# A change to a kernel

A Trainium2 kernel in Tile for eight cores. Each change is traced through the code before it is run; then its result is given, and at the end why.

## The inputs

From the reference program:

~~~python
D_MODEL = 1024
BATCH = 1
SEQ = 2048
DEPTH = 2
CTX_LEN = 256
GRID_W = 64
Q_BLOCK = 128
ROPE_THETA = 10000.0
EPS = 1e-6
MLA_HEADS = 6
MLA_Q_RANK = 256
MLA_KV_RANK = 128
MLA_NOPE = 64
MLA_ROPE = 32
MLA_V = 64
MLA_WIDTH = MLA_HEADS * MLA_V
GQA_HEADS = 6
GQA_KV_HEADS = 2
GQA_HEAD_DIM = 64
GQA_WIDTH = GQA_HEADS * GQA_HEAD_DIM
CONV_CH = 256
CONV_K = 31
MIX_WIDTH = MLA_WIDTH + GQA_WIDTH + CONV_CH
L_MLA_KV = 0
L_MLA_KR = L_MLA_KV + MLA_KV_RANK
L_GQA_K = L_MLA_KR + MLA_ROPE
L_GQA_V = L_GQA_K + GQA_KV_HEADS * GQA_HEAD_DIM
KV_COLS = L_GQA_V + GQA_KV_HEADS * GQA_HEAD_DIM
OFF_MLA_Q = 0
OFF_KV = OFF_MLA_Q + MLA_Q_RANK
OFF_GQA_Q = OFF_KV + KV_COLS
OFF_CONV = OFF_GQA_Q + GQA_WIDTH
OFF_GATE = OFF_CONV + 2 * CONV_CH
IN_COLS = OFF_GATE + MIX_WIDTH
kernel_name = "hybrid_mla_gqa_conformer_dit"
_drawn_inputs = setup_float32
def setup_float32(seed: int = 0) -> dict:
    key = jax.random.key(0)
    ks = jax.random.split(key, 24)
    f32 = jnp.float32
    nrm = lambda k, shape, s: jax.random.normal(k, shape, f32) * s
    L, D = DEPTH, D_MODEL
    return {
        'x': nrm(ks[0], (BATCH, SEQ, D), 1.0),
        'c': nrm(ks[1], (BATCH, D), 1.0),
        'ctx': nrm(ks[2], (BATCH, CTX_LEN, D), 1.0),
        'c_ctx': nrm(ks[3], (D,), 1.0),
        'norm_w': 1.0 + nrm(ks[4], (L, D), 0.05),
        'w_mod': nrm(ks[5], (L, D, 3 * D), 0.5 * D ** -0.5),
        'b_mod': nrm(ks[6], (L, 3 * D), 0.02),
        'w_in': nrm(ks[7], (L, D, IN_COLS), D ** -0.5),
        'mla_q_norm': 1.0 + nrm(ks[8], (L, MLA_Q_RANK), 0.05),
        'mla_w_uq': nrm(ks[9], (L, MLA_Q_RANK, MLA_HEADS * (MLA_NOPE + MLA_ROPE)), MLA_Q_RANK ** -0.5),
        'mla_kv_norm': 1.0 + nrm(ks[10], (L, MLA_KV_RANK), 0.05),
        'mla_w_ukv': nrm(ks[11], (L, MLA_KV_RANK, MLA_HEADS * (MLA_NOPE + MLA_V)), MLA_KV_RANK ** -0.5),
        'gqa_q_norm': 1.0 + nrm(ks[12], (L, GQA_HEAD_DIM), 0.05),
        'gqa_k_norm': 1.0 + nrm(ks[13], (L, GQA_HEAD_DIM), 0.05),
        'conv_dw_w': nrm(ks[14], (L, CONV_K, CONV_CH), CONV_K ** -0.5),
        'conv_dw_b': nrm(ks[15], (L, CONV_CH), 0.02),
        'conv_ln_w': 1.0 + nrm(ks[16], (L, CONV_CH), 0.05),
        'conv_ln_b': nrm(ks[17], (L, CONV_CH), 0.02),
        'conv_pw_w': nrm(ks[18], (L, CONV_CH, CONV_CH), CONV_CH ** -0.5),
        'conv_pw_b': nrm(ks[19], (L, CONV_CH), 0.02),
        'w_out': nrm(ks[20], (L, MIX_WIDTH, D), MIX_WIDTH ** -0.5),
        'final_norm_w': 1.0 + nrm(ks[21], (D,), 0.05),
    }
def setup_float32(seed=0):
    import zlib
    import numpy as np
    out = dict(_drawn_inputs(seed))
    spreads = {}
    factors = {'ctx': 8.0,
     'c_ctx': 7.48,
     'norm_w': 8.0,
     'b_mod': 6.087,
     'mla_q_norm': 8.0,
     'mla_w_uq': 4.122,
     'mla_kv_norm': 8.0,
     'gqa_q_norm': 8.0,
     'gqa_k_norm': 8.0,
     'conv_dw_b': 8.0,
     'conv_ln_w': 8.0,
     'conv_ln_b': 8.0,
     'conv_pw_b': 8.0}
    for name, (base, spread) in spreads.items():
        noise = np.random.default_rng([zlib.crc32(name.encode()), seed]).standard_normal(out[name].shape)
        drawn = base * np.exp(spread * noise) if base else spread * noise
        out[name] = __import__('jax').numpy.asarray(drawn.astype(out[name].dtype))
    for name, factor in factors.items():
        out[name] = (out[name] * factor).astype(out[name].dtype)
    return out
def setup_inputs():
    return {k: jnp.asarray(v).astype(jnp.bfloat16) for k, v in setup_float32(0).items()}
~~~

## The kernel

This version passes the check below. Parts that the changes do not touch are left out, as marked.

~~~python
import numpy as np
import concourse.bass as bass
from concourse import mybir
from concourse.masks import make_identity
from concourse.replica_groups import get_cc_xor_peer_info
F32, F16, BF16 = mybir.dt.float32, mybir.dt.float16, mybir.dt.bfloat16
AF, ALU, AX = mybir.ActivationFunctionType, mybir.AluOpType, mybir.AxisListType
ALL = ("core_a", "core_b", "hbm")
GROUPS = [list(range(8))]
EPS = 1e-6
KONE = 64.0
def input_shard_spec():
# ... lines 13 to 36 left out
TILES = [(0, 128), (128, 128), (256, 32)]
def kernel(tc, ins, outs):
    nc = tc.nc
    out = outs[0]
    V, S, P, T, SY = nc.vector, nc.scalar, nc.gpsimd, nc.tensor, nc.sync
    pid = nc.partition_id()
    from contextlib import ExitStack
    es = ExitStack()
    with es:
        cst = es.enter_context(tc.sbuf_pool(name="cst", bufs=1))
        wp = es.enter_context(tc.sbuf_pool(name="wp", bufs=1))
        st = es.enter_context(tc.sbuf_pool(name="st", bufs=2))
        kp = es.enter_context(tc.sbuf_pool(name="kp", bufs=1))
        dr = es.enter_context(tc.tile_pool(name="dr", bufs=1, space=bass.MemoryType.DRAM))
        pp = es.enter_context(tc.psum_pool(name="pp", bufs=2))
        cnt = [0]
        def ps_mm(dtype=F32, free=512):
            cnt[0] += 1
            return pp.tile([128, free], dtype, name=f"mm{cnt[0]}", tag="mm", bufs=3)
        def ps_st():
            cnt[0] += 1
            return pp.tile([128, 512], F32, name=f"st{cnt[0]}", tag="st", bufs=3)
        def ps_o(dtype=F32, free=512):
            cnt[0] += 1
            return pp.tile([128, free], dtype, name=f"po{cnt[0]}", tag="po", bufs=2)
        SLOT = {}
        for nm in ("xhat", "xb0", "xb1", "xb2", "gb0", "gb1"):
# ... lines 64 to 69 stand in the diff
            SLOT[nm] = ("A", 4608, 5)
        def stage():
            t = stile([128, 2048], F16, "stg")
            return [t[:, q * 768:(q + 1) * 768].rearrange("p (h d) -> p h d", h=6) for q in range(2)]
        SLOT["stg"] = SLOT["diag"] = ("big4", 4096, 3)
        def stile(shape, dtype, tag, bufs=None):
            cnt[0] += 1
            if tag in SLOT:
                slot, size, bufs = SLOT[tag]
                es_ = mybir.dt.size(dtype)
                free = int(np.prod(shape[1:]))
                t = st.tile([128, size // es_], dtype, name=f"{tag}{cnt[0]}", tag=slot, bufs=bufs)
                v = t[0:shape[0], 0:free]
                if len(shape) == 3:
                    v = v.rearrange("p (a b) -> p a b", b=shape[2])
                return v
            return st.tile(shape, dtype, name=f"{tag}{cnt[0]}", tag=tag, bufs=bufs)
        id32 = cst.tile([128, 128], F32, name="id32")
        id16 = cst.tile([128, 128], F16, name="id16")
        idb = cst.tile([128, 128], BF16, name="idb")
        make_identity(nc, id32[:])
        V.tensor_copy(id16[:], id32[:])
        V.tensor_copy(idb[:], id32[:])
        mhalf = cst.tile([128, 16], F32, name="mhalf")
        V.memset(mhalf[:], -0.5)
        vecc = cst.tile([16, 128], BF16, name="vecc")
        S.dma_start(out=vecc[0:8, :], in_=ins["c"][:, :].flatten().rearrange("(r p) -> r p", p=128))
        S.dma_start(out=vecc[8:16, :], in_=ins["c_ctx"][:].rearrange("(r p) -> r p", p=128))
        vec = cst.tile([86, 128], BF16, name="vec")
        row = {}
        at = 0
        for nm, n in (("norm_w", 16), ("b_mod", 48), ("mla_q_norm", 4),
# ... lines 102 to 104 left out
            S.dma_start(out=vec[at:at + n, :], in_=flat.rearrange("(r p) -> r p", p=128))
            row[nm] = at
            at += n
        dww = cst.tile([124, 128], BF16, name="dww")
        S.dma_start(out=dww[:], in_=ins["conv_dw_w"][:, :, :].flatten().rearrange("(r p) -> r p", p=128))
        wmt = wp.tile([128, 8, 1024], BF16, name="wmt", tag="w_out", bufs=1)
        wm = [wmt[:].rearrange("p a b -> p (a b)")[:, l * 3072:(l + 1) * 3072].rearrange("p (k n) -> p k n", k=8) for l in range(2)]
        for l in range(2):
            SY.dma_start(out=wm[l], in_=ins["w_mod"][l, :, :].rearrange("(k p) n -> p k n", p=128))
        x = [cst.tile([n, 1024], F32, name=f"x{i}") for i, (o, n) in enumerate(TILES)]
        xb = [stile([n, 1024], BF16, f"xb{i}", bufs=1) for i, (o, n) in enumerate(TILES)]
        SY.dma_start(out=xb[0][:], in_=ins["x"][0, 0:128, :])
        SY.dma_start(out=xb[1][:], in_=ins["x"][0, 128:256, :])
        SY.dma_start(out=xb[2][:], in_=ins["ctx"][0, :, :])
        WG = ((256, 672), (0, 256), (672, 1056), (1056, 1184, 1312, 1440), (1184, 1312, 1440, 1568),
              (1568, 1952), (1952, 2336), (2336, 2592))
        def load_weights(l, gate=None, first=0):
            src = ins["w_in"][l, :, :].rearrange("(k p) n -> p k n", p=128)
            wmap, wv = {}, []
# ... lines 124 to 130 stand in the diff
                    else:
                        w = wp.tile([128, 8, 416], BF16, name=f"w{l}_{gi}", tag="w_in", bufs=3)
                    at_ = 0
                    if gate is not None and gi >= first:
                        V.tensor_copy(w[:, 0, 0:1], gate)
                    for a, b in zip(g[::2], g[1::2]):
                        SY.dma_start(out=w[:, :, at_:at_ + b - a], in_=src[:, :, a:b])
                        wmap[a, b] = (w, at_ - a)
                        at_ += b - a
# ... lines 140 to 145 left out
            uq = wp.tile([128, 2, 576], BF16, name=f"uq{l}", tag="uq", bufs=1)
            SY.dma_start(out=uq[:], in_=ins["mla_w_uq"][l, :, :].rearrange("(k p) n -> p k n", p=128))
            ukv = wp.tile([128, 768], BF16, name=f"ukv{l}", tag="ukv", bufs=1)
            SY.dma_start(out=ukv[:], in_=ins["mla_w_ukv"][l, :, :])
            load_in((1, 2, 3, 4, 5, 6, 7))
            pw = wp.tile([128, 2, 256], BF16, name=f"pw{l}", tag="pw", bufs=2)
            SY.dma_start(out=pw[:], in_=ins["conv_pw_w"][l, :, :].rearrange("(k p) n -> p k n", p=128))
            return get, uq, ukv, pw
        def load_wout(l):
            wo = wp.tile([128, 8, 1024], BF16, name=f"wo{l}", tag="w_out", bufs=1)
            SY.dma_start(out=wo[:], in_=ins["w_out"][l, :, :].rearrange("(k p) n -> p k n", p=128))
# ... lines 157 to 159 left out
        P.dma_start(out=rope[:], in_=rtab[bass.ds(pid * 3, 3), :, :].rearrange("t p f -> p t f"))
# ... lines 161 to 206 left out
        wts = load_weights(0, modR[:, 0, 0:1], 1)
        MB = cst.tile([128, 24, 2, 2], F32, name="MB")
# ... lines 209 to 212 left out
        G = cst.tile([128, 2, 2, 8], F32, name="G")
# ... lines 214 to 218 left out
        def gate_bcast(l, s):
            gb = stile([128, 1024], F32, f"gb{s}", bufs=1)
            for hh in range(2):
                pg = ps_mm()
                for j in range(4):
                    gc = stile([128, 128], F32, "gcol")
                    V.tensor_copy(gc[:], MB[:, 16 + hh * 4 + j, l, s:s + 1].broadcast_to([128, 128]))
                    T.matmul(pg[:, j * 128:(j + 1) * 128], gc[:], id32[:], start=True, stop=True)
                S.copy(gb[:, hh * 512:(hh + 1) * 512], pg[:])
            return gb
        def rstd_of(ss, n, w, scale):
            ms = stile([128, 8], F32, "ms")
            rs = stile([128, 8], F32, "rs", bufs=6)
            P.tensor_scalar(ms[0:n, 0:w], ss, scale, EPS, op0=ALU.mult, op1=ALU.add)
            P.tensor_tensor(rs[0:n, 0:w], ms[0:n, 0:w], mhalf[0:n, 0:w], op=ALU.pow)
            return rs[0:n, 0:w]
        KB = [kp.tile([128, 8, 288], F16, name=f"kb{i}", tag=f"kb{i}", bufs=1) for i in range(6)]
        KCB = [kp.tile([128, 2, 8, 16], F16, name=f"kcb{i}") for i in range(6)]
        def init_kb():
            for i in (0, 1, 4, 2, 5, 3):
                for t in (KCB[i], KB[i]):
                    V.tensor_copy(t[96:128].rearrange("p a b -> p (a b)")[:, 0:1] if t is KB[i] else t[96:128, 0, 0, 0:1],
                                  modR[96:128, 0, 0:1])
                    P.memset(t[96:128], KONE if i < 4 else 0.0)
        kbn = [0, 0]
        negX = [cst.tile([128, 97], F16, name=f"negX{i}") for i in range(4)]
        for z in negX:
            P.memset(z[:], 0.0)
# ... lines 247 to 284 stand in the diff
                gw = gqw[:, j, l, :]
                for i in range(3):
                    V.scalar_tensor_tensor(tab[:, i, 0, :], rope[:, i, 64:128], f, gw, op0=ALU.mult, op1=ALU.mult)
                    sv = rope[:, i, 128:192].rearrange("p (a h f) -> p a h f", a=2, h=2)
                    gv = gw.rearrange("p (a h f) -> p a h f", a=2, h=2)
                    ov = tab[:, i, 1, :].rearrange("p (a h f) -> p a h f", a=2, h=2)
                    for q in range(2):
                        V.scalar_tensor_tensor(ov[:, :, q, :], sv[:, :, q, :], f, gv[:, :, 1 - q, :],
                                               op0=ALU.mult, op1=ALU.mult)
            def do_rope(src, n, nh, d, ct, stb, tag):
# ... lines 295 to 298 left out
                V.tensor_tensor(Av, src, ctb, op=ALU.mult)
                f = d // 4
                sv = src.rearrange("p h (a q f) -> p h a q f", a=2, q=2)
                bv = B[0:n, 0:nh, 0:d].rearrange("p h (a q f) -> p h a q f", a=2, q=2)
                tv = stb.rearrange("p (a q f) -> p a q f", a=2, q=2)
                for q in range(2):
                    V.tensor_tensor(bv[:, :, :, q, :], sv[:, :, :, 1 - q, :],
                                    tv[:, :, q, :].unsqueeze(1).broadcast_to([n, nh, 2, f]), op=ALU.mult)
                V.tensor_tensor(Av, Av, Bv, op=ALU.add)
                return Av
            def inproj(ps, o, n, a, b, k_parts):
                for k in range(8):
# ... lines 311 to 321 stand in the diff
                c32 = stile([128, 2, 128], F32, "c32")
                chi = stile([128, 2, 128], F16, "chi", bufs=3)
                clo = stile([128, 2, 128], F16, "clo", bufs=3) if hilo else None
                for j in range(nk):
                    gcol = VT[:, grow + j:grow + j + 1]
                    V.tensor_scalar(c32[:, j, 0:n], pt[:, j * n:(j + 1) * n], gcol, gscale, op0=ALU.mult, op1=ALU.mult)
                S.copy(chi[:, 0:nk, 0:n], c32[:, 0:nk, 0:n])
                if hilo:
                    V.tensor_tensor(clo[:, 0:nk, 0:n], c32[:, 0:nk, 0:n], chi[:, 0:nk, 0:n], op=ALU.subtract)
                res.extend([chi, clo][0:parts])
                yield
            def split(dst, src, sl, eng=V):
                S.copy(dst[0][sl], src)
                if hilo:
                    eng.tensor_tensor(dst[1][sl], src, dst[0][sl], op=ALU.subtract)
# ... lines 337 to 348 stand in the diff
                        try:
# ... lines 350 to 356 stand in the diff
            P.memset(VS[:, :, :, 64:65], 1.0)
            P.memset(VCt[:, :, 64:65], 1.0)
            def kv_chain(i):
                o, n = TILES[i]
                ps = ps_mm()
                inproj(ps[0:n, 0:416], o, n, 256, 672, parts)
                kv = stile([128, 416], F32, "kv")
                S.copy(kv[0:n, :], ps[0:n, 0:416])
                yield
                sq = stile([128, 416], F32, "sq")
                ss = stile([128, 8], F32, "kss", bufs=3)
                S.activation(sq[0:n, 0:128], kv[0:n, 0:128], AF.Square, accum_out=ss[0:n, 0:1])
                S.activation(sq[0:n, 160:288], kv[0:n, 160:288], AF.Square)
                V.tensor_reduce(ss[0:n, 1:3], sq[0:n, 160:288].rearrange("p (g d) -> p g d", g=2), axis=AX.X, op=ALU.add)
                V.tensor_scalar(ss[0:n, 1:3], ss[0:n, 1:3], 2.0, None, op0=ALU.mult)
                rs = rstd_of(ss[0:n, 0:3], n, 3, 1.0 / 128)
                yield
                ct = []
                yield from normT(kv[0:n, 0:128], n, 1, rs[:, 0:1], row["mla_kv_norm"] + l, 1.0, ct)
                pks = []
                for g in range(2):
                    pk = ps_mm()
                    for q in range(parts):
                        T.matmul(pk[0:n, 0:384], ct[q][:, 0, 0:n], ukv[:, g * 384:(g + 1) * 384], start=(q == 0), stop=(q == parts - 1))
                    pks.append(pk[0:n, 0:384].rearrange("p (h d) -> p h d", h=3))
                vdst = VS[:, i, :, :] if i < 2 else VCt[:]
                stg = stage()
                for g in range(2):
                    split(stg, pks[g][:, :, 0:64], (slice(0, n), slice(g * 3, g * 3 + 3), slice(0, 64)))
                    S.copy(vdst[:, g * 3:g * 3 + 3, 0:64], pks[g][:, :, 64:128])
                P.tensor_copy(vdst[:, 6:8, 0:64], kv[0:n, 288:416].rearrange("p (g d) -> p g d", g=2))
# ... lines 388 to 394 stand in the diff
                    P.memset(stg[q][0:n, 0:2, 64:96], 0.0)
                gk = stile([128, 2, 64], F32, "gk")
                V.tensor_tensor(gk[0:n], kv[0:n, 160:288].rearrange("p (g d) -> p g d", g=2),
                                rs[:, 1:3].unsqueeze(2).broadcast_to([n, 2, 64]), op=ALU.mult)
# ... lines 399 to 424 stand in the diff
                qb = stile([128, 640], F32, "qb")
                for a, b, w0 in ((0, 256, 0), (256, 640, 416)):
                    ps = ps_st()
                    inproj(ps[0:n, 0:b - a], o, n, a + w0, b + w0, parts)
                    S.copy(qb[0:n, a:b], ps[0:n, 0:b - a])
                yield
                sq = stile([128, 640], F32, "sqq", bufs=1)
                ss = stile([128, 8], F32, "kss", bufs=3)
                S.activation(sq[0:n, 0:256], qb[0:n, 0:256], AF.Square, accum_out=ss[0:n, 0:1])
                S.activation(sq[0:n, 256:640], qb[0:n, 256:640], AF.Square)
                V.tensor_reduce(ss[0:n, 1:7], sq[0:n, 256:640].rearrange("p (g d) -> p g d", g=6), axis=AX.X, op=ALU.add)
                V.tensor_scalar(ss[0:n, 1:7], ss[0:n, 1:7], 4.0, None, op0=ALU.mult)
                rs = rstd_of(ss[0:n, 0:7], n, 7, 1.0 / 256)
                yield
                ct = []
                yield from normT(qb[0:n, 0:256], n, 2, rs[:, 0:1], row["mla_q_norm"] + 2 * l, 96.0 ** -0.5, ct)
                q32 = stile([128, 6, 96], F32, "q32")
                for g in range(2):
                    pq = ps_mm()
                    for k in range(2):
                        for q in range(parts):
                            T.matmul(pq[0:n, 0:288], ct[q][:, k, 0:n], uq[:, k, g * 288:(g + 1) * 288],
                                     start=(k == 0 and q == 0), stop=(k == 1 and q == parts - 1))
                    S.copy(q32[0:n, g * 3:g * 3 + 3, :], pq[0:n, 0:288].rearrange("p (h d) -> p h d", h=3))
                yield
                stg = stage()
                split(stg, q32[0:n, :, 0:64], (slice(0, n), slice(0, 6), slice(0, 64)))
# ... lines 452 to 456 left out
            QB = {}
            def q_gqa(i):
                o, n = TILES[i]
                qb, rs = QB[i]
                stg = stage()
# ... lines 462 to 469 left out
                yield
                heads_T(stg, QS, n, o, 6, 6, (128, 96) if hilo else (96,))
            P.memset(QS[0][96:128, 0:6 if hilo else 12, :], 0.0)
            if hilo:
                P.memset(QS[1][96:128, :, :], 0.0)
            interleave(q_chain(i) for i in range(2 if last else 3))
            ntok = 256 if last else 288
            YC = stile([128, 2, 348], F16, "YC", bufs=1)
            if not last:
                P.memset(YC[:], 0.0)
            HB = stile([128, 2, 4, 15], F16, "HB", bufs=1)
            if last:
                P.memset(HB[:], 0.0)
            def chmajor(ps, a):
                for k in range(8):
                    T.matmul(ps, w(k, a, a + 128), hh[0][:, k, 0:ntok], start=(k == 0), stop=(k == 7))
            for c in range(2):
                pa, pg = ps_st(), ps_st()
                chmajor(pg[:, 0:ntok], 1312 + c * 128)
                chmajor(pa[:, 0:ntok], 1056 + c * 128)
                th = stile([128, 288], F32, "th")
                S.activation(th[:, 0:ntok], pg[:, 0:ntok], AF.Tanh, scale=0.5)
                V.scalar_tensor_tensor(YC[:, c, 15:271], th[:, 0:256], 1.0, pa[:, 0:256], op0=ALU.add, op1=ALU.mult)
                if not last:
                    V.scalar_tensor_tensor(YC[:, c, 301:333], th[:, 256:288], 1.0, pa[:, 256:288], op0=ALU.add, op1=ALU.mult)
            P.tensor_copy(HB[:, :, 0, :], YC[:, :, 15:30])
            P.tensor_copy(HB[:, :, 1, :], YC[:, :, 256:271])
# ... lines 497 to 504 stand in the diff
                chmajor(pg[:, 0:ntok], 1568 + j * 128)
                th = stile([128, 288], F32, "th")
# ... lines 507 to 513 stand in the diff
            wd = 256 if last else 318
            CVs, late = {}, {}
            def halo():
              with tc.issue_after(late[0].ins):
                for c in range(2):
                    V.tensor_copy(YC[:, c, 0:15], HR[:, bass.ds(pid, 1), c * 60 + 15:c * 60 + 30].rearrange("p a t -> p (a t)"))
                    V.tensor_copy(YC[:, c, 271:286], HR[:, bass.ds(pid + 2, 1), c * 60:c * 60 + 15].rearrange("p a t -> p (a t)"))
                    if not last:
                        V.tensor_copy(YC[:, c, 286:301], HR[:, bass.ds(pid, 1), c * 60 + 45:c * 60 + 60].rearrange("p a t -> p (a t)"))
                        V.tensor_copy(YC[:, c, 333:348], HR[:, bass.ds(pid + 2, 1), c * 60 + 30:c * 60 + 45].rearrange("p a t -> p (a t)"))
            def conv_pe(c):
                pc = ps_mm()
                dg = {}
                def diags(u):
                    dg[u] = stile([128, 16, 128], BF16, "diag")
                    with tc.issue_after(late[0].ins):
                        for t in range(u * 16, min(31, u * 16 + 16)):
                            V.tensor_scalar(dg[u][:, t % 16, :], idb[:], DWT[:, l, t, c:c + 1], None, op0=ALU.mult)
                diags(0)
                yield
                diags(1)
                yield
                for t in range(31):
                    T.matmul(pc[:, 0:wd], dg[t // 16][:, t % 16, :], YC[:, c, t:t + wd], start=(t == 0), stop=(t == 30))
                    if t % 5 == 4 and t < 30:
                        yield
# ... lines 540 to 544 left out
            def conv_ln(i):
                    o, n = TILES[i]
                    co = o if i < 2 else 286
                    pt = ps_mm()
# ... lines 549 to 554 left out
                    rs = rstd_of(mv[0:n, 1:2], n, 1, 1.0)
                    z = stile([128, 256], F32, "z")
                    V.tensor_scalar(z[0:n], pt[0:n, 0:256], mv[0:n, 0:1], rs, op0=ALU.subtract, op1=ALU.mult)
                    yield
                    pt2 = ps_mm()
                    for c in range(2):
                        T.transpose(pt2[:, c * 128:c * 128 + n], z[0:n, c * 128:(c + 1) * 128], id32[0:n, 0:n])
                    for c in range(2):
                        zz = stile([128, 128], F32, "zz")
                        lw, lb = row["conv_ln_w"] + 2 * l + c, row["conv_ln_b"] + 2 * l + c
                        V.tensor_scalar(zz[:, 0:n], pt2[:, c * 128:c * 128 + n], VT[:, lw:lw + 1], VT[:, lb:lb + 1],
                                        op0=ALU.mult, op1=ALU.add)
                        th = stile([128, 288], F32, "th")
                        S.activation(th[:, 0:n], zz[:, 0:n], AF.Tanh, scale=0.5)
                        V.scalar_tensor_tensor(cT[:, c, o:o + n], th[:, 0:n], 1.0, zz[:, 0:n], op0=ALU.add, op1=ALU.mult)
            def conv_pw():
                hb = stile([128, 2], F32, "hb")
                V.tensor_scalar(hb[:], VT[:, row["conv_pw_b"] + 2 * l:row["conv_pw_b"] + 2 * l + 2], 0.5, None, op0=ALU.mult)
                for m in range(2):
                    pc = ps_mm()
                    for c in range(2):
                        T.matmul(pc[:, 0:ntok], pw[:, c, m * 128:(m + 1) * 128], cT[:, c, 0:ntok], start=(c == 0), stop=(c == 1))
                    tmp = stile([128, 288], F32, "th")
                    S.activation(tmp[:, 0:ntok], pc[:, 0:ntok], AF.Identity, bias=hb[:, m:m + 1], scale=0.25)
                    V.tensor_tensor(yT[:, 6 + m, 0:ntok], tmp[:, 0:ntok], gT[:, 6 + m, 0:ntok], op=ALU.mult)
            KT, KC = {}, {}
            def load_one(kh, q):
                cnt[0] += 1
# ... lines 583 to 588 stand in the diff
                    pieces = [(0, 64, KD[0]), (64, 128, KD[1])]
                for a, b, kd in pieces:
                    SY.dma_start(out=kt[a:b, :, :], in_=kd[0:b - a, :, cols])
                for a, b, kd in pieces:
# ... lines 593 to 600 stand in the diff
            def load_lo(kh):
                if hilo and 1 not in KT[kh]:
                    load_one(kh, 1)
            O = {}
            def get_o(j, i):
                if (j, i) not in O:
                    O[j, i] = stile([TILES[i][1], 2, 64], F16, f"O{i}")
                return O[j, i]
            def finish(j, i):
                o, n = TILES[i]
                pt = ps_mm(F16, 1024)
                T.transpose(pt[:, 0:n], O[j, i][:].rearrange("p h d -> p (h d)"), id16[0:n, 0:n])
                V.tensor_tensor(yT[:, j, o:o + n], pt[:, 0:n], gT[:, j, o:o + n], op=ALU.mult)
            def kvh(h):
                return h if h < 6 else 6 + (h - 6) // 3
            def neg_dve(mx, n):
# ... lines 617 to 620 left out
                V.tensor_scalar(z[0:n, 96:97], m1[0:n], 1.0 / KONE, None, op0=ALU.mult)
                return z
            def neg_pe(h, z, n, o):
                pr = ps_mm()
                T.matmul(pr[0:97, 0:n], z[0:n, :], id16[0:n, 0:n], start=True, stop=True)
                late[0] = V.tensor_copy(QS[1 if hilo and h >= 6 else 0][96:97, h, o:o + n], pr[96:97, 0:n])
            MX, NZ = {}, {}
            def s_part(h, j):
                kt = KT[kvh(h)][0]
# ... lines 630 to 655 left out
            def kchunk(kh, a_, rows, c):
                kt = KT[kh][a_]
# ... lines 658 to 701 left out
            def do_part(h, j, wait):
                s_part(h, j)
                if j in (4, 9, 10):
                    negw.append([wait, h, {4: 0, 9: 1, 10: 2}[j]])
            def do_negs(force=False):
                for e in negw:
                    e[0] -= 1
                while negw and (force or negw[0][0] < 0):
                    _, h, t = negw.pop(0)
# ... lines 711 to 714 left out
            def slot(h, extra):
# ... lines 716 to 725 left out
                kt = KT[h]
                for g in range(9):
# ... lines 728 to 732 left out
                    if g % 4 == 0:
                        pt = stile([128, 8, 256], BF16, "pt")
# ... lines 735 to 799 left out
                        pts.append(stile([128, 6, 384], BF16, "pt"))
# ... lines 801 to 818 left out
            def out_proj(i, a, ks):
                o, n = TILES[i]
                ps = ps_mm()
                for k in ks:
                    T.matmul(ps[0:n, :], yT[:, k, o:o + n], wo[:, k, a:a + 512], start=(k == ks[0]), stop=(k == ks[-1]))
                tmp = stile([128, 512], F32, "otmp")
                V.tensor_tensor(tmp[0:n], ps[0:n, :], GB[min(i, 2) // 2][0:n, a:a + 512], op=ALU.mult)
                V.tensor_tensor(x[i][:, a:a + 512], x[i][:, a:a + 512], tmp[0:n], op=ALU.add)
            with tc.manual_schedule(engines={mybir.EngineType.PE}):
# ... lines 828 to 832 left out
                tl = range(2 if last else 3)
                nop = lambda: None
                qg = [q_gqa(i) for i in tl]
                for j in range(10 if last else 11):
# ... lines 837 to 839 left out
                for ge in qg:
                    next(ge, None)
                gates(4)
                for t in tl:
                    o, n = TILES[t]
# ... lines 845 to 847 left out
                for ge in qg:
                    next(ge, None)
                cg = [conv_pe(c) for c in range(2)]
                lng = [conv_ln(i) for i in tl]
                lnstep = [nop] + [lambda ge=ge: next(ge, None) for ge in lng]
                EX = {
                    1: [halo] + ([] if last else [next_weights]),
                    2: [lambda: next(cg[0], None)] * 8 + [lambda: list(cg[0])],
                    3: [lambda: next(cg[1], None)] * 8 + [lambda: list(cg[1])],
                    4: lnstep,
                    5: lnstep,
                }
                FULL = (6, 7, 0, 1, 2, 3, 4, 5)
                UX = {
# ... lines 862 to 870 stand in the diff
                    unit(u, list(UX[u]))
                if last:
                    S.activation(mhalf[:, 0:1], id32[:, 0:1], AF.Sqrt)
                pump(0)
# ... lines 875 to 881 stand in the diff
                fw = stile([128, 1024], BF16, "fw")
                P.dma_start(out=fw[:], in_=ins["final_norm_w"][:].partition_broadcast(128))
                obs.append(fw)
            junk = stile([128, 1024], BF16, "junk", bufs=1)
            ss = stile([128, 1], F32, "ss", bufs=3)
            S.activation(junk[:], x[i][:], AF.Square, accum_out=ss[:])
            rst = stile([128, 1], F32, "m1", bufs=4)
            ms = stile([128, 1], F32, "m1", bufs=4)
            V.tensor_scalar(ms[:], ss[:], 1.0 / 1024, EPS, op0=ALU.mult, op1=ALU.add)
            S.activation(ms[:], ms[:], AF.Sqrt)
            V.reciprocal(rst[:], ms[:])
            rs = rst[:]
            ob = stile([128, 1024], BF16, "ob")
            V.scalar_tensor_tensor(ob[:], x[i][:], rs, obs[0][:], op0=ALU.mult, op1=ALU.mult)
            obs.append(ob)
# ... lines 897 to 904 stand in the diff
        fin = [[(a, wp.tile([128, 3, 1024], BF16, name=f"finw{a}", tag="w_in", bufs=3)) for a in (1, 4, 7)],
               [(1, fq)] + [(4 + 2 * i, t[:, 0:2048].rearrange("p (r f) -> p r f", r=2)) for i, t in enumerate(fk)]]
        tiles = [[t[:] for _, t in parts] for parts in fin]
        with tc.collective(replica_groups=GROUPS, shared_outs=tiles[0] + tiles[1], sems=2) as cc_:
            for arm in tc.SwitchCoreId([mybir.EngineType.Pool, mybir.EngineType.SP], n=128):
                r = arm.logical % 8
                if r:
                    peer = get_cc_xor_peer_info(arm.logical, r)
# ... lines 913 to 916 left out
                else:
                    cc_.wait_entry_barrier(synchronizes=tiles[0] + tiles[1])
                    inc = sum(bin(get_cc_xor_peer_info(arm.logical + q, q).peer_dma_mask).count("1") for q in range(1, 8))
                    for i in range(2):
                        SY.dma_start(out=ov[i, :, 0, :], in_=obs[1 + i][:])
                        cc_.wait_inc(cc_.sems[i], inc, acquire=tiles[i])
                        for (a, t), b in zip(fin[i], [e[0] for e in fin[i][1:]] + [8]):
                            SY.dma_start(out=ov[i, :, a:b, :], in_=t[:, 0:b - a, :])
~~~

## The check

Each version is built for the chip and then run in the instruction-level simulator with its race detector on. The run must end, and the outputs must be finite and agree with the reference within bounds. A version can fail by a data race, a semaphore race, a deadlock, NaN or inf, wrong values, a read of memory that it has not written, or a refusal by the build. The simulator fills memory that was never written with NaN and refuses most reads of bytes that still belong to an earlier tile. Tile gives a tile its slot at its first write; tiles of one tag take their slots in the order in which the code first writes them, while other ready work may be reordered; a deadlock over slots is found when the kernel is built. The race detector takes semaphore waits and drains, with what follows from them, as order. Queue order serves between TensorE's matmuls and transposes, except in the row-tile case below; on another engine it does not order a compute instruction's write after an earlier compute instruction's read, whatever the distance. It also counts as data races, when nothing orders them, two engines on one PSUM bank and 32-partition quadrant, reads included; two matmuls from different row tiles of one tiling mode into one bank and quadrant; and two Pool instructions in which different Q7 cores both read or both write the same 16 partitions, the cores being counted from each operand's start partition. A wait on an engine's compute instruction covers its earlier compute instructions. Most reads of SBUF or PSUM bytes last written under another tensor's name are refused, padding included.

## Change 1, to the kernel above

~~~diff
--- before.py
+++ after.py
@@ -64,6 +64,7 @@
             SLOT[nm] = ("big4", 4096, 3)
         for nm in ("kv", "sq", "qb", "sqq", "q32", "ropeA", "ropeB", "gq", "gk", "h32", "otmp", "cx", "c32", "z", "junk", "ccv", "fw", "ob"):
             SLOT[nm] = ("mid", 2560, 8)
+        SLOT["KSa"] = SLOT["KSb"] = ("mid", 2560, 8)
         for nm in ("th", "zz", "scp"):
             SLOT[nm] = ("sm", 1280, 5)
         for nm in ("h0", "h1", "KS0", "KS1", "pt"):
@@ -124,7 +125,7 @@
             def load_in(gs):
                 for gi in gs:
                     g = WG[gi]
-                    if gi in (3, 4):
+                    if gi in (3, 4) and l == 0:
                         if gi == 3:
                             wv.append(cst.tile([128, 2, 8, 256], BF16, name=f"wv{l}", tag="VX"))
                         w = wv[0][:, gi - 3, :, :]
@@ -247,38 +248,51 @@
         nx = [0]
         HR = cst.tile([128, 10, 120], F16, name="HR")
         P.memset(HR[:], 0.0)
-        def layer(l, wts):
-            w, uq, ukv, pw = wts
+        nwts = []
+        def layer(l, wts, nxt=None):
+            w, uq, ukv, pw = wts[0]
             last = l == 1
             hilo = l == 0
             parts = 2 if hilo else 1
             hh = [stile([128, 8, 288], F16, f"h{i}", bufs=1) for i in range(parts)]
-            xhs = []
-            for i, (o, n) in enumerate(TILES):
-                junk = stile([128, 1024], BF16, "junk", bufs=1)
-                ss = stile([128, 1], F32, "ss", bufs=3)
-                S.activation(junk[0:n, :], x[i][:], AF.Square, accum_out=ss[0:n, :])
-                rs = rstd_of(ss[0:n, :], n, 1, 1.0 / 1024)
-                xh = stile([128, 1024], F32, "xhat")
-                V.tensor_scalar(xh[0:n, :], x[i][:], rs, None, op0=ALU.mult)
-                xhs.append(xh)
-            for k in range(8):
-                pt = ps_mm()
-                for i, (o, n) in enumerate(TILES):
-                    T.transpose(pt[:, o:o + n], xhs[i][0:n, k * 128:(k + 1) * 128], id32[0:n, 0:n])
-                for s, o, n in ((0, 0, 256), (1, 256, 32)):
-                    if hilo or k % 2 == 0:
-                        S.activation(hh[0][:, k, o:o + n], pt[:, o:o + n], AF.Identity,
-                                     bias=MB[:, k, l, s:s + 1], scale=G[:, l, s, k:k + 1])
-                    else:
-                        V.tensor_scalar(hh[0][:, k, o:o + n], pt[:, o:o + n], G[:, l, s, k:k + 1],
-                                        MB[:, k, l, s:s + 1], op0=ALU.mult, op1=ALU.add)
-                if hilo:
-                    h32 = stile([128, 288], F32, "h32")
-                    for s, o, n in ((0, 0, 256), (1, 256, 32)):
-                        V.tensor_scalar(h32[:, o:o + n], pt[:, o:o + n], G[:, l, s, k:k + 1],
-                                        MB[:, k, l, s:s + 1], op0=ALU.mult, op1=ALU.add)
-                    (P if k % 4 == 3 else V).tensor_tensor(hh[1][:, k, :], h32[:], hh[0][:, k, :], op=ALU.subtract)
+            def h_phase(tl):
+                segs = [(TILES[i][0], TILES[i][1], i // 2) for i in tl]
+                xhs = []
+                for i in tl:
+                    o, n = TILES[i]
+                    junk = stile([128, 1024], BF16, "junk", bufs=1)
+                    ss = stile([128, 1], F32, "ss", bufs=3)
+                    S.activation(junk[0:n, :], x[i][:], AF.Square, accum_out=ss[0:n, :])
+                    rs = rstd_of(ss[0:n, :], n, 1, 1.0 / 1024)
+                    xh = stile([128, 1024], F32, "xhat")
+                    V.tensor_scalar(xh[0:n, :], x[i][:], rs, None, op0=ALU.mult)
+                    xhs.append(xh)
+                yield
+                if tl == (0, 1, 2):
+                    segs = [(0, 256, 0), (256, 32, 1)]
+                for k in range(8):
+                    pt = ps_mm()
+                    for xh, i in zip(xhs, tl):
+                        o, n = TILES[i]
+                        T.transpose(pt[:, o:o + n], xh[0:n, k * 128:(k + 1) * 128], id32[0:n, 0:n])
+                    for o, n, sx in segs:
+                        if hilo or k % 2 == 0:
+                            S.activation(hh[0][:, k, o:o + n], pt[:, o:o + n], AF.Identity,
+                                         bias=MB[:, k, l, sx:sx + 1], scale=G[:, l, sx, k:k + 1])
+                        else:
+                            V.tensor_scalar(hh[0][:, k, o:o + n], pt[:, o:o + n], G[:, l, sx, k:k + 1],
+                                            MB[:, k, l, sx:sx + 1], op0=ALU.mult, op1=ALU.add)
+                    if hilo:
+                        h32 = stile([128, 288], F32, "h32")
+                        for o, n, sx in segs:
+                            V.tensor_scalar(h32[:, o:o + n], pt[:, o:o + n], G[:, l, sx, k:k + 1],
+                                            MB[:, k, l, sx:sx + 1], op0=ALU.mult, op1=ALU.add)
+                        (P if k % 4 == 3 else V).tensor_tensor(hh[1][:, k, :], h32[:], hh[0][:, k, :], op=ALU.subtract)
+                    if k % 2:
+                        yield
+            if not last:
+                for _ in h_phase((0, 1, 2)):
+                    pass
             Cq = stile([128, 3, 2, 64], F32, "Cq", bufs=1)
             Ck = stile([128, 3, 2, 64], F32, "Ck", bufs=1)
             for tab, j, f in ((Cq, 0, 0.125), (Ck, 1, 1.0)):
@@ -311,11 +325,14 @@
                     for q in range(k_parts):
                         T.matmul(ps, hh[q][:, k, o:o + n], w(k, a, b), start=(k == 0 and q == 0),
                                  stop=(k == 7 and q == k_parts - 1))
+            early = [False]
+            def ps_x(dtype=F32, free=512):
+                return ps_mm(dtype, free) if early[0] else ps_o(dtype, free)
             def normT(src, n, nk, rs, grow, gscale, res):
                 xh = stile([128, 256], F32, "cx")
                 V.tensor_scalar(xh[0:n, 0:nk * 128], src, rs, None, op0=ALU.mult)
                 yield
-                pt = ps_o()
+                pt = ps_x()
                 for j in range(nk):
                     T.transpose(pt[:, j * n:(j + 1) * n], xh[0:n, j * 128:(j + 1) * 128], id32[0:n, 0:n])
                 yield
@@ -337,12 +354,12 @@
             def heads_T(stg, dst, n, o, h0, nh, rows):
                 for q in range(parts):
                     r = rows[q]
-                    pt = ps_o(F16, 1024)
+                    pt = ps_x(F16, 1024)
                     for h in range(nh):
                         T.transpose(pt[0:r, h * n:(h + 1) * n], stg[q][0:n, h, 0:r], id16[0:n, 0:n])
                     (S.copy if q == 0 or (nh == 6 and h0 == 0) else V.tensor_copy)(dst[q][0:r, h0:h0 + nh, o:o + n],
                                                           pt[0:r, 0:nh * n].rearrange("p (h n) -> p h n", h=nh))
-            def interleave(gens):
+            def weave(gens):
                 gens = list(gens)
                 while gens:
                     for g in list(gens):
@@ -350,7 +367,18 @@
                             next(g)
                         except StopIteration:
                             gens.remove(g)
-            KS = [stile([96, 8, 288], F16, f"KS{i}", bufs=1) for i in range(parts)]
+                    yield
+            def interleave(gens):
+                for _ in weave(gens):
+                    pass
+            if last:
+                KS = [stile([96, 8, 160], F16, "KSa"), stile([96, 8, 128], F16, "KSb")]
+            else:
+                KS = [stile([96, 8, 288], F16, f"KS{i}", bufs=1) for i in range(parts)]
+            def ks_at(i):
+                if not last:
+                    return KS, TILES[i][0]
+                return ([KS[1]], 0) if i == 1 else ([KS[0]], 64 * i)
             VS = stile([128, 2, 8, 65], F16, "VS", bufs=1)
             VCt = stile([32, 8, 65], F16, "VCt", bufs=1)
             VCS = stile([16, 2, 8, 65], F16, "VCS", bufs=1)
@@ -388,7 +416,7 @@
                 kr = do_rope(kv[0:n, 128:160].unsqueeze(1), n, 1, 32, rope[0:n, i, 0:32], rope[0:n, i, 32:64], "kr")
                 split(stg, kr.broadcast_to([n, 6, 32]), (slice(0, n), slice(0, 6), slice(64, 96)))
                 yield
-                heads_T(stg, KS, n, o, 0, 6, (96, 96))
+                heads_T(stg, ks_at(i)[0], n, ks_at(i)[1], 0, 6, (96, 96))
                 yield
                 stg = stage()
                 for q in range(parts):
@@ -399,26 +427,43 @@
                 gr = do_rope(gk[0:n], n, 2, 64, Ck[0:n, i, 0, :], Ck[0:n, i, 1, :], "gk")
                 split(stg, gr, (slice(0, n), slice(0, 2), slice(0, 64)))
                 yield
-                heads_T(stg, KS, n, o, 6, 2, (96, 96))
-            interleave(kv_chain(i) for i in range(3))
-            if l == 0:
-                init_kb()
-            SY.dma_start(out=VCS[:, 0, :, :], in_=VCt[0:16])
-            SY.dma_start(out=VCS[:, 1, :, :], in_=VCt[16:32])
-            KD = [dr.tile([96, 8, 8 * 288], F16, name=f"KD{l}_{q}") for q in range(parts)]
-            VX = cst.tile([128, 8, 1040], F16, name=f"VX{l}", tag="VX")
-            VC = cst.tile([128, 1040], F16, name=f"VC{l}", tag="VC")
-            sends = [(KD[q][:, :, :], KS[q][:].rearrange("p h t -> p (h t)"), "R p f -> S p R f") for q in range(parts)]
-            sends += [(VX[:], VS[:].rearrange("p a h d -> p (a h d)"), "R p f -> S p R f"),
-                      (VC[:], VCS[:].rearrange("p a h d -> p (a h d)"), "R p f -> S (R p) f"),
-                      ]
+                heads_T(stg, ks_at(i)[0], n, ks_at(i)[1], 6, 2, (96, 96))
+            if last:
+                KD = [dr.tile([96, 8, 8 * 160], F16, name="KDa"), dr.tile([96, 8, 8 * 128], F16, name="KDb")]
+            else:
+                KD = [dr.tile([96, 8, 8 * 288], F16, name=f"KD{l}_{q}") for q in range(parts)]
+            ksend = [(d[:, :, :], k[:].rearrange("p h t -> p (h t)"), "R p f -> S p R f") for d, k in zip(KD, KS)]
             def send(part):
                 with tc.collective(replica_groups=GROUPS, shared_outs=[d for d, _, _ in part], sems=len(part)) as cc_:
                     incs = [cc_.remote_dma_broadcast_einops(d, a, remote_sem=sm, repeat=pat)
                             for (d, a, pat), sm in zip(part, cc_.sems)]
                     for (d, a, pat), sm, inc in zip(part, cc_.sems, incs):
                         cc_.wait_inc(sm, inc, acquire=[d])
-            send(sends[0:1])
+            if last:
+                early[0] = True
+                yield
+                yield from h_phase((0, 2))
+                yield from weave(kv_chain(i) for i in (0, 2))
+                send(ksend[0:1])
+                yield
+                early[0] = False
+                for _ in h_phase((1,)):
+                    pass
+                interleave([kv_chain(1)])
+            else:
+                interleave(kv_chain(i) for i in range(3))
+                init_kb()
+            SY.dma_start(out=VCS[:, 0, :, :], in_=VCt[0:16])
+            SY.dma_start(out=VCS[:, 1, :, :], in_=VCt[16:32])
+            VX = cst.tile([128, 8, 1040], F16, name=f"VX{l}", tag="VX")
+            VC = cst.tile([128, 1040], F16, name=f"VC{l}", tag="VC")
+            vsend = [(VX[:], VS[:].rearrange("p a h d -> p (a h d)"), "R p f -> S p R f"),
+                     (VC[:], VCS[:].rearrange("p a h d -> p (a h d)"), "R p f -> S (R p) f")]
+            if last:
+                send(ksend[1:])
+                send(vsend)
+            else:
+                send(ksend[0:1])
             QS = [stile([128, 12, 288], F16, f"QS{i}", bufs=1) for i in range(parts)]
             def q_chain(i):
                 o, n = TILES[i]
@@ -497,8 +542,8 @@
             if not last:
                 P.tensor_copy(HB[:, :, 2, :], YC[:, :, 301:316])
                 P.tensor_copy(HB[:, :, 3, :], YC[:, :, 318:333])
-            sends.append((HR[:, 1:9, :], HB[:].rearrange("p c s t -> p (c s t)"), "R p f -> S p R f"))
-            send(sends[1:])
+            hsend = [(HR[:, 1:9, :], HB[:].rearrange("p c s t -> p (c s t)"), "R p f -> S p R f")]
+            send(hsend if last else ksend[1:] + vsend + hsend)
             gT = stile([128, 8, 288], F16, "gT", bufs=1)
             def gates(j):
                 pg = ps_st()
@@ -507,7 +552,6 @@
                 S.activation(th[:, 0:ntok], pg[:, 0:ntok], AF.Tanh, scale=0.5)
                 V.scalar_tensor_tensor(gT[:, j, 0:ntok], th[:, 0:ntok], 1.0, pg[:, 0:ntok], op0=ALU.add, op1=ALU.mult)
             wo = load_wout(l)
-            nwts = []
             def next_weights():
                 with tc.issue_after(late[0].ins):
                     nwts.append(load_weights(1, HR[:, 1, 0:1]))
@@ -583,6 +627,16 @@
                 bi = kbn[0] % 4 if q == 0 else 4 + kbn[1] % 2
                 kt, kc = KB[bi], KCB[bi]
                 kbn[q] += 1
+                KT.setdefault(kh, {})[q] = kt
+                KC[kh, q] = kc
+                if last:
+                    a, b = kh * 160, kh * 128
+                    SY.dma_start(out=kt[0:96, :, 0:128], in_=KD[0][:, :, a:a + 128])
+                    SY.dma_start(out=kt[0:96, :, 256:288], in_=KD[0][:, :, a + 128:a + 160])
+                    for u in range(2):
+                        SY.dma_start(out=kc[0:96, u, :, :], in_=KD[0][:, :, a + 128 + u * 16:a + 144 + u * 16])
+                    SY.dma_start(out=kt[0:96, :, 128:256], in_=KD[1][:, :, b:b + 128])
+                    return
                 cols = slice(kh * 288, (kh + 1) * 288)
                 pieces = [(0, 96, KD[q])]
                 if hilo and kh >= 6 and q == 1:
@@ -593,8 +647,6 @@
                     for u in range(2):
                         SY.dma_start(out=kc[a:b, u, :, :],
                                      in_=kd[0:b - a, :, kh * 288 + 256 + u * 16:kh * 288 + 272 + u * 16])
-                KC[kh, q] = kc
-                KT.setdefault(kh, {})[q] = kt
             def load_hi(kh):
                 if kh not in KT:
                     load_one(kh, 0)
@@ -862,9 +914,16 @@
                     0: [nop, conv_pw],
                     1: [nop] * 8 + [lambda: GB.__setitem__(0, gate_bcast(l, 0))] + [nop] * 4
                        + ([] if last else [lambda: GB.__setitem__(1, gate_bcast(l, 1))]),
-                    2: [nop] * 11 + [f for i in tl if i != 1 for a in (0, 512) for f in (lambda i=i, a=a: out_proj(i, a, FULL), nop)],
-                    3: ([final_half] if last else []) + [nop] * 12 + [lambda a=a: out_proj(1, a, FULL[:6]) for a in (0, 512)],
+                    2: [nop] * 11 + [lambda i=i, a=a: out_proj(i, a, FULL) for i in tl if i != 1 for a in (0, 512)],
+                    3: [final_half] if last else [],
                 }
+                step = lambda: next(nxt, None)
+                if not last:
+                    UX[2] += [step] * 3
+                    UX[3] = [step] * 12
+                UX[3] += [nop] * (12 - len(UX[3])) + [lambda a=a: out_proj(1, a, FULL[:6]) for a in (0, 512)]
+                if not last:
+                    UX[3] += [step] * 4
                 for h in range(6):
                     slot(h, list(EX.get(h, [])))
                 for u in range(4):
@@ -875,7 +934,6 @@
                 do_pend()
             for a in (0, 512):
                 out_proj(1, a, (4, 5))
-            return nwts[0] if nwts else None
         obs = []
         def final(i):
             if not i:
@@ -897,8 +955,11 @@
         ov = out[0, :, :].rearrange("(r i p) f -> i p r f", r=8, i=2)
         def final_half():
             final(0)
-        nw = layer(0, wts)
-        layer(1, nw)
+        second = layer(1, nwts)
+        for _ in layer(0, [wts], second):
+            pass
+        for _ in second:
+            pass
         final(1)
         fq = st.tile([128, 3, 1024], BF16, name="finq", tag="QS1", bufs=1)
         fk = [kp.tile([128, 2304], BF16, name=f"fink{i}", tag=f"kb{i}", bufs=1) for i in (4, 5)]
~~~

### Trace

1. The diff, in order.
- SLOT: "KSa" and "KSb" join tag "mid" (2560 B, 8 bufs).
- `load_in`: groups 3 and 4 of layer 1 go to "w_in" (3 bufs) instead of tag "VX".
- `layer` becomes a generator with `wts[0]` and `nxt`; `h_phase(tl)` replaces the norm and transpose block.
- `normT` and `heads_T` use `ps_x`, which is "mm" while `early[0]` is set and "po" otherwise.
- `interleave` is built on `weave`, which yields once a round.
- Layer 1's KS is split into [96,8,160] and [96,8,128], with `ks_at`.
- Layer 1's KD is KDa/KDb; the sends are regrouped into `ksend`, `vsend`, `hsend`.
- `nwts` moves out of `layer`; `load_one` gets a layer 1 branch.
- UX[2] and UX[3] call `step`, that is `next(nxt, None)`.
- The tail creates `second`, runs layer 0 with it, then drains `second`.

2. SLOT. KSa holds 8·160·2 = 2560 B, exactly the slot; KSb holds 8·128·2 = 2048 B. Both are taken through `stile`, so three-dimensional views come back. No pool grows.

3. Are KSa and KSb fully written before they are sent? `ks_at(0)` gives offset 0, columns 0 to 127. `ks_at(2)` gives 64·2 = 128, columns 128 to 159. `ks_at(1)` gives KSb at 0. Heads 0 to 5 and 6 to 7 are written with 96 rows, and `P.memset(stg[q][0:n, 0:2, 64:96], 0.0)` fills the GQA rows. Every sent byte has a writer.

4. The K layout. KDa is [96, 8, 1280], each rank's row being (h t) with t = 160. For kh = 0, `KD[0][:, :, 0:128]` goes to columns 0:128 and 128:160 goes to 256:288; for kh = 7, a = 1120 and the end is 1280. KDb ends at 7·128 + 128 = 1024. The two `kc` loads take 16 columns each, [96, 8, 16] on both sides. Shapes and bounds close.

5. Weights. Layer 1's groups 3 and 4 are 256 columns wide, inside 416. With three slots, group 3 takes group 0's slot, 4 takes 1's, 5 takes 2's, 6 takes 3's and 7 takes 4's. The uses run kv (0), q (1, 2), conv (3, 4), gates (5, 6, 7), so each slot frees before its successor is needed. `nwts` is filled by `next_weights` in EX[1], before any step in unit 2, so `wts[0]` exists at the first step.

6. Is the early part fed by finished x? `h_phase((0, 2))` reads x[0] and x[2]. UX[2] now holds 11 nops, four `out_proj` calls for tiles 0 and 2, then three steps, so those additions are written before the first read. x[1] is not final there: it still lacks `out_proj(1, a, FULL[:6])` in UX[3] and `out_proj(1, a, (4, 5))` after the units. Layer 1 must therefore stay suspended at the `yield` before `early[0] = False` until layer 0 has ended.

7. How many steps reach that yield?
- Step 1: setup, up to the bare `yield` after `early[0] = True`.
- Step 2: the `yield` after `xhs`.
- Steps 3 to 6: `if k % 2: yield` at k = 1, 3, 5, 7.
- `kv_chain` yields after the kv copy, after `rstd_of`, three times in `normT`, after the kr split, after the first `heads_T` and after the gr split: 8 in all. `weave` yields inside `while gens`, so eight rounds yield, and the ninth, in which both chains raise StopIteration, yields too. That is nine, steps 7 to 15.
- Step 16: `send(ksend[0:1])`, then `yield`.
So step 16 is the last one that is allowed.

8. How many steps are listed? `UX[2] += [step] * 3`, `UX[3] = [step] * 12`, and at the end `UX[3] += [step] * 4`, which makes 19. After UX[2] the count is 3, after the twelve it is 15, then come the two `out_proj` calls, and the four trailing calls are steps 16, 17, 18 and 19.

9. Does `unit` call every entry? Its body is left out. The old UX[2] had 11 + 8 = 19 entries, the last useful one, `out_proj(2, 512)`, at index 17, so unit 2 made at least 18 calls. The new UX[2] has 11 + 4 + 3 = 18 entries and the new UX[3] has 12 + 2 + 4 = 18. If unit 3 offers as many calls as unit 2, or drains what is left, all 19 steps run. For unit 3 itself the old lists prove only 15 calls (`final_half`, 12 nops, two `out_proj`). Exactly 15 without a drain would end on step 16; that remains the one open way out.

10. What does step 17 do? It resumes after the last yield of `layer(1)`: `early[0] = False`, `h_phase((1,))`, `interleave([kv_chain(1)])`, the sends, q, conv, attention, `out_proj`. No yield remains in that body; the remaining ones belong to inner generators. `next` therefore runs all of layer 1 inside layer 0's unit 3, and steps 18 and 19 find the generator exhausted.

11. What follows for slots? Layer 1 calls `load_wout(1)`: `wo` has tag "w_out", bufs=1. Its first write needs layer 0's `wo` released, and that release needs all readers of layer 0's tile. One reader pair is `out_proj(1, a, (4, 5))` of layer 0, traced only after the units return, hence after all of layer 1.

12. Can PE run layer 0's late matmuls first? Layer 1's `out_proj` calls from its units stand in a `tc.manual_schedule` over PE, entered while layer 0's own is still open, so PE keeps the written order: layer 1's `out_proj` matmuls come before layer 0's (4, 5) pair. The former wait for the new `wo`, whose DMA waits for the slot, whose release waits for the latter. The cycle is closed. A builder that refuses a nested manual schedule would stop earlier, but the printed lines show no such rule.

13. Values, were the cycle absent: `h_phase((1,))` would read x[1] before the k = 4, 5 terms are added, so layer 1's second token tile would be computed from an incomplete residual. That ranks after the cycle, because a slot deadlock is found at the build.

14. PSUM. `early` moves the kv chains' transposes to "mm", 3 bufs, beside the "po" accumulators. Each transpose tile is read by the S or V copies that follow it, and none is held across the send. No additional standing hold is visible.

15. Weighing. The layouts, the split K exchange and the weight rotation close. The step count does not: 16 yields against 19 calls lets layer 1 run through inside layer 0, and the single `w_out` slot with fixed PE order makes a circular wait. The doubt is whether the unseen `unit` drops trailing entries, and whether nesting is refused outright. The forecast is a deadlock found when the kernel is built.

Verdict before the run: it deadlocks (chance of passing: 27 in 100).

### Result

The version deadlocked.

~~~text
concourse.bass_interp.DeadlockException: Deadlock detected!
Tile QS0975_4265 (needed by I-4266, InstMemset from kernel.py::517) is waiting for a slot of tag 'QS0' of pool 'st' (bufs=1); all of that tag's slots are held by QS0123_770.
Tile wo1_4453 (needed by I-4454, InstDMACopy from kernel.py::157) is waiting for a slot of tag 'w_out' of pool 'wp' (bufs=1); all of that tag's slots are held by wo0_1133.
Tile gcol1472_6079 (needed by I-6080, InstTensorCopy from kernel.py::226) is waiting for a slot of tag 'gcol' of pool 'st' (bufs=2); all of that tag's slots are held by gcol1470_6073, gcol1471_6076.
Tile w1_6_1721 (needed by I-1722, InstTensorCopy from kernel.py::136) is waiting for a slot of tag 'w_in' of pool 'wp' (bufs=3); all of that tag's slots are held by w1_3_1710, w1_4_1714, w1_5_1718.
Tile VX1_4253 (needed by I-4259, InstRemoteDMABroadcastHostgenTriggerAnt from kernel.py::437) is waiting for a slot of tag 'VX' of pool 'cst' (bufs=1); all of that tag's slots are held by VX0_764.
Tile VC1_4254 (needed by I-4259, InstRemoteDMABroadcastHostgenTriggerAnt from kernel.py::437) is waiting for a slot of tag 'VC' of pool 'cst' (bufs=1); all of that tag's slots are held by VC0_765.
Tile stg1059_4582 (needed by I-4583, InstMemset from kernel.py::507) is waiting for a slot of tag 'big4' of pool 'st' (bufs=3); all of that tag's slots are held by gb0720_3309, stg1007_4376, stg1055_4571.
Tile po1011_4393 (needed by I-4394, InstMatmult from kernel.py::359) is waiting for a slot of tag 'po' of pool 'pp' (bufs=2); all of that tag's slots are held by po1010_4385, po865_3831.
If the tiles on a line above must be live at the same time, raise bufs= for their tag or give some of them another tag.
Core 0, ins I-1723, InstDMACopy from kernel.py::138 deadlocked waiting for instruction I-1722, InstTensorCopy from kernel.py::136 to complete in instruction I-1723
[cut]
~~~

## Trying a fix

Steps 7, 8 and 10 found it: call 17 of 19 traces all of layer 1 early. QS0975 behind QS0123 and po1011 behind po865 show PE stuck before wo1_4453, held by wo0_1133. Exactly 16 steps are needed; the three surplus trailing calls are the fault.

~~~diff
--- before.py
+++ after.py
@@ -924,5 +924,5 @@
                 UX[3] += [nop] * (12 - len(UX[3])) + [lambda a=a: out_proj(1, a, FULL[:6]) for a in (0, 512)]
                 if not last:
-                    UX[3] += [step] * 4
+                    UX[3] += [step]
                 for h in range(6):
                     slot(h, list(EX.get(h, [])))
~~~

Three plus twelve plus one calls end on the yield after `send(ksend[0:1])`; layer 1 resumes only after `out_proj(1, a, (4, 5))`, so QS0, `w_out` and the PSUM accumulators can be released first. If the unit skips the last call, the final drain makes it. Allocated tile po1010 suggests PE already passed the early steps. What remains is that the deadlock may hide a race or a value fault: `out_proj` for tile 2 now comes earlier, in units whose bodies are left out. Chance of passing: 70 in 100.

The patched version passed the check.

The patched version passed in the simulator and was not run on a chip. Three, twelve and one calls keep every early step, so the patch cures the fault and gives up none of that overlap. "Exactly 16 steps are needed" is false: 16 is the most allowed, since fewer are made up by `for _ in second`. That the left-out `unit` makes the last call was not shown.

## Why change 1 failed

The rule is plain generator behaviour: `next` past the last `yield` runs the body to its end. A tag with bufs=1 then makes the new tile wait for every reader of the old one, including readers not yet traced. The wait is a deadlock only where such a reader must in turn come after work that needs the new tile. Call 17 is made inside layer 0's `tc.manual_schedule` over PE, and the message shows layer 1's transposes into po1011 waiting while QS0123 and VX0 of layer 0 are still held; the readers that would release those two stand in left-out lines. Before the change `layer` was an ordinary function, and `layer(1, nw)` was called only after layer 0 had returned, so all of layer 0's readers were written first.

On a chip. The build stops while the instructions are being ordered, so no program exists and nothing reaches a chip.

The trace in hindsight. The forecast was right, and steps 7, 8 and 10 decided it; the recount agrees. Step 11's `w_out` wait is in the message.

Step 5 is not refuted: the patched version keeps the same rotation, and the "w_in" tiles named in the message belong to layer 1 itself, whose conv and gate matmuls were stalled.

Step 14 looked only at the early part. After `early[0] = False` the transposes take "po" again, and the message shows a wait there. So "No additional standing hold is visible" does not hold for what step 17 traces.

Step 9 rested on the left-out `unit`; the deadlock, gone once the surplus calls were cut, shows that more than 16 calls ran. Nesting was not refused first. Layer 0's (4, 5) pair is printed after the `with tc.manual_schedule` block, not inside it, so PE order alone does not put it behind layer 1's matmuls as step 12 says; the `w_out` cycle closes through `finish`, whose transposes the last `do_pend()` writes inside the block after call 17 and whose results in `yT` the pair reads. Step 13's incomplete x[1] was not run; the patched version lacks it, since layer 1 stays suspended until layer 0 ends.

To carry over. When a generator is advanced by a fixed list of calls inside another layer, count its yields, with the last `weave` round, in which the chains end, against the calls, and check what a surplus call would trace while the outer layer's tiles still hold slots that the traced work needs.
